# A change to a kernel

A Trainium2 kernel in raw Bass. Each change is traced through the code before it is run; then its result is given, and at the end why.

## The inputs

From the reference program:

~~~python
D_MODEL = 1024
BATCH = 1
SEQ = 128
DEPTH = 2
DEC_BATCH = 1
DEC_SEQ = 512
PAST_LEN = 256
GRID_W = 64
MIX_WIDTH = D_MODEL
ATT_WIDTH = MIX_WIDTH // 2
CONV_WIDTH = MIX_WIDTH - ATT_WIDTH
N_ATT_HEADS = 4
V_HEAD_DIM = ATT_WIDTH // N_ATT_HEADS
QK_HEAD_DIM = V_HEAD_DIM // 2
N_CONV_GROUPS = 8
CONV_K = 3
ROPE_BASE = 10000.0
D_FF = 2816
N_EXPERTS = 8
TOP_K = 2
D_FF_EXPERT = 1408
N_DENSE = (DEPTH + 1) // 2
N_MOE = DEPTH // 2
N_MOD = 6
Q_BLOCK = 128
NORM_EPS = 1e-6
IN_COLS = 3 * ATT_WIDTH + 3 * CONV_WIDTH
kernel_name = 'hybrid_diffattn_shortconv_prefix_dit_step'
_drawn_inputs = setup_inputs
def setup_inputs(seed: int = 0) -> dict:
    key = jax.random.key(seed)
    ks = jax.random.split(key, 21)
    f32 = jnp.float32
    def nrm(k, shape, s):
        return jax.random.normal(k, shape, f32) * s
    return {
        'x_prompt': nrm(ks[0], (BATCH, SEQ, D_MODEL), 1.0),
        'x_sample': nrm(ks[1], (DEC_BATCH, DEC_SEQ, D_MODEL), 1.0),
        'cache_k': nrm(ks[2], (DEC_BATCH, DEPTH, PAST_LEN, N_ATT_HEADS, 2, QK_HEAD_DIM), 1.0),
        'cache_v': nrm(ks[3], (DEC_BATCH, DEPTH, PAST_LEN, N_ATT_HEADS, V_HEAD_DIM), 1.0),
        'c': nrm(ks[4], (DEC_BATCH, D_MODEL), 1.0),
        'c_ctx': nrm(ks[5], (D_MODEL,), 1.0),
        'w_ada': nrm(ks[6], (DEPTH, D_MODEL, N_MOD * D_MODEL), 0.5 * D_MODEL ** -0.5),
        'b_ada': nrm(ks[7], (DEPTH, N_MOD * D_MODEL), 0.01),
        'norm_mix_g': 1.0 + nrm(ks[8], (DEPTH, D_MODEL), 0.02),
        'norm_ffn_g': 1.0 + nrm(ks[9], (DEPTH, D_MODEL), 0.02),
        'w_in': nrm(ks[10], (DEPTH, D_MODEL, IN_COLS), D_MODEL ** -0.5),
        'lambda_qk': nrm(ks[11], (DEPTH, 4, QK_HEAD_DIM), 0.1),
        'subln_g': 1.0 + nrm(ks[12], (DEPTH, V_HEAD_DIM), 0.02),
        'conv_w': nrm(ks[13], (DEPTH, CONV_K, CONV_WIDTH), CONV_K ** -0.5),
        'w_out': nrm(ks[14], (DEPTH, MIX_WIDTH, D_MODEL), MIX_WIDTH ** -0.5),
        'w_gu_dense': nrm(ks[15], (N_DENSE, D_MODEL, 2 * D_FF), D_MODEL ** -0.5),
        'w_down_dense': nrm(ks[16], (N_DENSE, D_FF, D_MODEL), D_FF ** -0.5),
        'w_router': nrm(ks[17], (N_MOE, D_MODEL, N_EXPERTS), D_MODEL ** -0.5),
        'w_gu_moe': nrm(ks[18], (N_MOE, N_EXPERTS, D_MODEL, 2 * D_FF_EXPERT), D_MODEL ** -0.5),
        'w_down_moe': nrm(ks[19], (N_MOE, N_EXPERTS, D_FF_EXPERT, D_MODEL), D_FF_EXPERT ** -0.5),
        'final_g': 1.0 + nrm(ks[20], (D_MODEL,), 0.02),
    }
def setup_inputs(seed=0):
    import zlib
    import numpy as np
    out = dict(_drawn_inputs(seed))
    spreads = {}
    factors = {'norm_mix_g': 2.804,
     'norm_ffn_g': 3.576,
     'subln_g': 24.885,
     'final_g': 8.812,
     'cache_k': 8.0,
     'cache_v': 8.0}
    for name, (base, spread) in spreads.items():
        noise = np.random.default_rng([zlib.crc32(name.encode()), seed]).standard_normal(out[name].shape)
        drawn = base * np.exp(spread * noise) if base else spread * noise
        out[name] = __import__('jax').numpy.asarray(drawn.astype(out[name].dtype))
    for name, factor in factors.items():
        out[name] = (out[name] * factor).astype(out[name].dtype)
    return out
~~~

## The kernel

This version passes the check below. Parts that the changes do not touch are left out, as marked.

~~~python
from contextlib import ExitStack
import concourse.bass as bass
from concourse import mybir
P = 128
D = 1024
KB = D // P
CTX, LAT, PAST = 128, 512, 256
T = CTX + LAT
HALF = T // 2
TT = T // P
NKEY = LAT + PAST
KCOLS = T + PAST
KT = KCOLS // P
LAYERS = 2
HEADS, QK, VH = 4, 64, 128
CONV_BLOCKS = 4
EXPERTS = 8
CAP = 208
ROUNDS = -(-T // CAP)
ST = -(-CAP // P)
ROWS = [min(P, CAP - P * _i) for _i in range(ST)]
FF = 1408
FB = FF // P
EPS = 1e-6
CHUNK = 8 * P
RAW, SPLIT = 6, 3
ADA_CH, IN_CH, OUT_CH, UNIT_CH = 48, 24, 8, 33
LAM_INIT = [0.8 - 0.6 * 2.718281828459045 ** (-0.3 * l) for l in range(LAYERS)]
SWAP = [(i + 16) % 32 for i in range(32)]
F32 = mybir.dt.float32
F32R = mybir.dt.float32r
U32 = mybir.dt.uint32
I32 = mybir.dt.int32
ALU = mybir.AluOpType
ACT = mybir.ActivationFunctionType
AX = mybir.AxisListType.X
SEGMENTS = [(0, slice(0, CTX), slice(0, CTX), 0), (0, slice(CTX, HALF), slice(CTX, HALF), 1),
            (1, slice(0, HALF), slice(HALF, T), 1)]
TOKENS_OF = [(slice(0, CTX), 0), (slice(CTX, T), 1)]
def unit_groups():
    groups = []
    for c in range(2 * FB):
        groups.append((c, c, True, True, [(i, i) for i in range(KB)]))
    pieces = [(d, k) for d in range(KB) for k in range(FB)]
    for c in range(FB):
        part = [(i, *pieces[8 * c + i]) for i in range(8)]
        for d in sorted({p[1] for p in part}):
            mine = [(i, k) for i, dd, k in part if dd == d]
            groups.append((2 * FB + c, 2 * FB + d, mine[0][0] == 0, mine[-1][1] == FB - 1, mine))
    return groups
UNIT = unit_groups()
EXPERT = [("gather", i, i, None) for i in range(2)] + [("turn", i, 2 + i, None) for i in range(ST)] \
    + [("scatter", d, 4 + d, None) for d in range(KB)] + [("gu", c, 12 + c, c) for c in range(2 * FB)] \
    + [("down", k, 34, 2 * FB + k) for k in range(FB)]
EXPERT_BLOCKS = 36
EXPERT_OPERANDS = 2 + FB + ST
MORE = (ROUNDS - 1) * EXPERTS
LAST_E = EXPERTS - 1
FAR = 65536.0
def main_items():
    out = [("idx", 0, 0), ("tr", 0, 0), ("tr", 0, 1)]
    for e in range(EXPERTS):
        for c in range(2 * FB):
            out.append(("gu", e, c))
            if e < LAST_E and c == 13:
                out.append(("idx", e + 1, 0))
            if e == LAST_E and c in (5, 6):
                out.append(("turn", e, c - 5))
            if e == LAST_E and 7 <= c < 7 + TT:
                out.append(("comb", e, c - 7))
            if e == LAST_E and 13 <= c < 13 + KB:
                out.append(("mix", e, c - 13))
        if e < LAST_E:
            out += [("tr", e + 1, 0), ("tr", e + 1, 1)]
        out += [("down", e, k) for k in range(FB)]
    return out
def main_plan():
    rows, q, g, n = [], 0, 0, 0
    for kind, e, i in main_items():
        if kind == "comb":
            rows.append((kind, e, i, None, None, None))
            continue
        c = n if kind in ("gu", "down") else None
        rows.append((kind, e, i, q, g if kind != "down" else g - (2 if i else 0), c))
        q += 1
        g += (2 if i == 0 else 0) if kind == "down" else 1
        n += c is not None
    return rows, q, g, n
MAIN, MAIN_Q, MAIN_G, MAIN_N = main_plan()
LO_BASE = [0]
for _e in range(EXPERTS):
    LO_BASE.append(LO_BASE[-1] + 2 + FB + (ST if _e == LAST_E else 0))
ADA_FIRST = [("rows", 0, 0), ("rows", 0, 1), ("rows", 1, 0), ("turn", 0, 0), ("norm", 0, 0), ("rows", 1, 1),
             ("spread", 0, 0), ("turn", 1, 0)]
ADA_BLOCK = {("rows", 0): 0, ("rows", 1): 1, ("turn", 0): 2, ("turn", 1): 3, ("norm", 0): 4, ("spread", 0): 4}
QUAD = 4
def mingle(items, groups, allowed):
    ada = [("rows", g, q) for g in groups for q in range(2)]
    spots = [i for i in range(len(items)) if allowed(i)]
    at = {}
    for n, row in enumerate(ada):
        i = n * len(spots) // len(ada)
        at.setdefault(spots[i], []).append(("ada",) + row)
        if row[2] == 1:
            at.setdefault(spots[min(i + 1, len(spots) - 1)], []).append(("ada", "turn", row[1], 0))
    out = []
    for i, item in enumerate(items):
        out.append(item)
        out += at.get(i, [])
    return out
DENSE = mingle([("unit", u, i) for u in range(2) for i in range(len(UNIT))], range(5, 9),
               lambda i: i > 1 and i % len(UNIT) < 2 * FB)
IN_KINDS = [("k", j) for j in range(4)] + [("q", j) for j in range(4)] + [("v", j) for j in range(4)] \
    + [("gc", j) for j in range(4)] + [("xin", j) for j in range(4)] + [("gb", j) for j in range(4)]
IN_SEQ = {l: [] for l in range(LAYERS)}
for _c, (_kind, _j) in enumerate(IN_KINDS):
    for _l in range(LAYERS):
        IN_SEQ[_l].append((_kind, _j))
        if _kind == "gc":
            IN_SEQ[_l].append(("turn", _j))
IN_SEQ[0] = mingle(IN_SEQ[0], range(2, 5), lambda i: i > 0)
IN_SEQ[1] = mingle(IN_SEQ[1], range(9, 12), lambda i: i > 0)
def numbered(seq):
    out, c = [], 0
    for item in seq:
        has = item[0] == "unit" and UNIT[item[2]][2] or item[0] not in ("turn", "unit", "ada")
        out.append((item, c if has else None))
        c += has
    return out, c
def blocks_of(seq):
    at, count, out = {}, 0, []
    for item in seq:
        key = item if item[0] == "ada" else (item[1], UNIT[item[2]][1])
        if key not in at:
            at[key] = count
            count += 1
        out.append(at[key])
    return out, count
IN_ITEMS = {l: numbered(IN_SEQ[l]) for l in range(LAYERS)}
DENSE_ITEMS = numbered(DENSE)
DENSE_BLOCKS = blocks_of(DENSE)
# ... lines 142 to 160 left out
AT = plan()
NORM_AT = [(0, ADA_FIRST.index(("norm", 0, 0)), ADA_BLOCK["norm", 0]), AT[0, "norm2"], AT[1, "norm1"],
           AT[1, "norm2"], AT["final"]]
SPREAD_AT = [ADA_FIRST.index(("spread", 0, 0))] + [_at[1] + 1 for _at in NORM_AT[1:]]
ROWS_AT = [AT[0, "ada"][1] + ADA_FIRST.index(("rows", 0, 0))] + [
    AT[_l, _stage][1] + _i for _l, _stage, _seq in ((0, "in", IN_SEQ[0]), (0, "ffn", DENSE), (1, "in", IN_SEQ[1]))
    for _i, _item in enumerate(_seq) if _item[:2] == ("ada", "rows")]
ROWS_FIRST = [AT[0, "ada"][1] + ADA_FIRST.index(("rows", _g, _q)) for _g in range(2) for _q in range(2)]
STEPS = [(h, t, 0, CTX) if t == 0 else (h, t, CTX, NKEY) for h in range(HEADS) for t in range(TT)]
NS = len(STEPS)
def tails(i):
    return sum(nk > 512 for _, _, _, nk in STEPS[:i + 1])
TAILS = tails(NS - 1)
def hybrid_step(nc, xT, condT, ada_w, in_w, out_w, gu_w, down_w, router_w, b_ada, g_mix, g_ffn, g_fin, lam_qk,
                subln, conv_w, kcT, vc, cos, sin, ident, iota, below, moe_down_w, y, newk, newv):
    with ExitStack() as ctx:
        def sb(name, shape, dt=F32, c=ctx):
            return c.enter_context(nc.sbuf_tensor(name, shape, dt))
        def sem(name):
            return ctx.enter_context(nc.semaphore(name))
# ... lines 181 to 233 left out
        before = sb("before", [P, TT + 1, EXPERTS])
# ... lines 235 to 265 left out
        with ExitStack() as ffn:
            act_hi = sb("act_hi", [P, FB, T], F32R, c=ffn)
            act_lo = sb("act_lo", [P, FB, T], F32R, c=ffn)
        with ExitStack() as moe:
            with ExitStack() as hs:
                hraw = sb("hraw", [P, KB, T], c=hs)
                lgT = sb("lgT", [EXPERTS, T], c=hs)
            hg = sb("hg", [P, KB, 2, CAP], F32R, c=moe)
            ea_hi = sb("ea_hi", [P, FB, CAP], F32R, c=moe)
            ea_lo = sb("ea_lo", [P, FB, CAP], F32R, c=moe)
            sel = sb("sel", [P, TT, CAP], F32R, c=moe)
            selT = sb("selT", [P, 2, ST, T], F32R, c=moe)
            hst = sb("hst", [P, 2, D], c=moe)
            with ExitStack() as rows_:
                gx = sb("gx", [P, ST, D], c=rows_)
                ey = sb("ey", [P, ST, D], c=rows_)
            ey_hi = sb("ey_hi", [P, ST, D], F32R, c=moe)
            ey_lo = sb("ey_lo", [P, ST, D], F32R, c=moe)
        ht_hi = a_hi[:].rearrange("p a b -> p (a b)").rearrange("p (t d) -> p t d", t=TT)
        ht_lo = a_lo[:].rearrange("p a b -> p (a b)").rearrange("p (t d) -> p t d", t=TT)
        ps = ctx.enter_context(nc.psum_tensor("ps", [P, 4, 2, 512], F32))
        S = ps[:, 0:3].rearrange("p a b c -> p a (b c)")
        PT = ps[:, 3].rearrange("p b c -> p (b c)")[:, 0:NKEY]
        OT = ps[:, 3, 1, NKEY - 512:512].rearrange("p (a b) -> p a b", a=2)
        raw_full = [sem(f"raw_full{i}") for i in range(RAW)]
        hi_done = sem("hi_done")
        lo_done = sem("lo_done")
        mm_done = sem("mm_done")
        blk_free = sem("blk_free")
        cond_in = sem("cond_in")
        consts_in = sem("consts_in")
        late_in = sem("late_in")
        x_in = [sem(f"x_in{kb}") for kb in range(KB)]
        cache_in = [sem(f"cache_in{l}") for l in range(LAYERS)]
        ones_set = sem("ones_set")
        dve_step = sem("dve_step")
        cs_clear = sem("cs_clear")
        fold_ready = sem("fold_ready")
        ada_full = sem("ada_full")
        pro_full = [sem(f"pro_full{i}") for i in range(3)]
        cs_ready = sem("cs_ready")
        mod_ready = sem("mod_ready")
        x_new = sem("x_new")
        sq_done = sem("sq_done")
        ss_add = sem("ss_add")
        root_done = sem("root_done")
        diag_ready = sem("diag_ready")
        att_diag = sem("att_diag")
        xn_done = sem("xn_done")
        h_done = sem("h_done")
        ahi_done = sem("ahi_done")
        alo_done = sem("alo_done")
        kq_raw = sem("kq_raw")
        kq_ready = sem("kq_ready")
        vt_ready = sem("vt_ready")
        gcx_ready = sem("gcx_ready")
        conv_ready = sem("conv_ready")
        vtok_ready = sem("vtok_ready")
        row_done = sem("row_done")
        lam_sum = sem("lam_sum")
        lam_exp = sem("lam_exp")
        scores_done = sem("scores_done")
        max_done = sem("max_done")
        exp_done = sem("exp_done")
        comb_done = sem("comb_done")
        scores_even = sem("scores_even")
        tr_done = sem("tr_done")
        tr_tail = sem("tr_tail")
        pt_tail = sem("pt_tail")
        pt_ready = sem("pt_ready")
        pv_done = sem("pv_done")
        att_ready = sem("att_ready")
        att_sq = sem("att_sq")
        att_root = sem("att_root")
        att_norm = sem("att_norm")
        silu_done = sem("silu_done")
        gate_sum = sem("gate_sum")
        up_sum = sem("up_sum")
        gate_part = sem("gate_part")
        up_part = sem("up_part")
        t_done = sem("t_done")
        dv_ready = sem("dv_ready")
        ev_ready = sem("ev_ready")
        lgT_ready = sem("lgT_ready")
        mask_ready = sem("mask_ready")
        most_ready = sem("most_ready")
        gates_set = sem("gates_set")
        gates_hi = sem("gates_hi")
        gates_ready = sem("gates_ready")
        ht_done = sem("ht_done")
        ht_out = sem("ht_out")
        tok_set = sem("tok_set")
        tok_hi = sem("tok_hi")
        tok_ready = sem("tok_ready")
        slots_ready = sem("slots_ready")
        gx_in = sem("gx_in")
        ey_ready = sem("ey_ready")
        ey_free = sem("ey_free")
        yg_out = sem("yg_out")
        zeroed = sem("zeroed")
        places_ready = sem("places_ready")
        early_in = sem("early_in")
        late_rows = sem("late_rows")
        weighed = sem("weighed")
        comb_ready = sem("comb_ready")
        hst_in = sem("hst_in")
        hst_hi = sem("hst_hi")
        hst_lo = sem("hst_lo")
        rcol_set = sem("rcol_set")
        rank_moved = sem("rank_moved")
        sel_ready = sem("sel_ready")
        selT_ready = sem("selT_ready")
        gslot_ready = sem("gslot_ready")
        yblk = sem("yblk")
        out_done = sem("out_done")
        k_out = sem("k_out")
        v_out = sem("v_out")
        FC0 = 2 * FB
        h_rows = nc.dram_tensor("h_rows", (T, D), F32, kind="Internal").ap()
        y_rows = nc.dram_tensor("y_rows", (LAST_E * CAP, D), F32, kind="Internal").ap()
        block = ctx.enter_context(nc.Block())
        count = 0
        operand = {}
        for l in range(LAYERS):
            for what, k in (("h1", KB), ("cat", KB), ("h2", KB), ("act", 2 * FB if l % 2 == 0 else 0)):
                if l % 2 and what == "h2":
                    k = 0
                operand[l, what] = count
                count += k
        @block.sync
        def _(sp):
            def load(n, src, it=0, per=0):
                if n >= RAW:
                    sp.wait_ge(lo_done, n - RAW + 1 + per * it)
                sp.dma_start(raw[:, n % RAW, :], src).then_inc(raw_full[n % RAW], 16)
            def load_cache(l):
                sp.dma_start(kT[:, :, T:KCOLS], kcT[l]).then_inc(cache_in[l], 16)
                sp.dma_start(vtok[:, TT:KT, :], vc[l]).then_inc(cache_in[l], 16)
            def quad(l, grp, q):
                return ada_w[l, KB * grp + QUAD * q:KB * grp + QUAD * (q + 1)].rearrange("c p d -> p c d")
            def load_rows(u, l, grp, q):
                sp.wait_ge(mm_done, ROWS_AT[u - 1] + 1)
                sp.dma_start(ada_raw[:], quad(l, grp, q)).then_inc(ada_full, 16)
            sp.dma_start(cond[:], condT).then_inc(cond_in, 16)
            sp.dma_start(ada_raw[:], quad(0, 0, 0)).then_inc(ada_full, 16)
            for dst, src in ((bada, b_ada), (idn, ident), (gmix, g_mix)):
                sp.dma_start(dst[:], src).then_inc(consts_in, 16)
            for kb in range(KB):
                sp.dma_start(x[:, kb, :], xT[:, kb, :]).then_inc(x_in[kb], 16)
                if kb == KB // 2 - 1:
                    sp.dma_start(ada_pro[:, 0], quad(0, 0, 1)).then_inc(pro_full[0], 16)
            for q in range(2):
                sp.dma_start(ada_pro[:, 1 + q], quad(0, 1, q)).then_inc(pro_full[1 + q], 16)
            n, u = 0, 1
            late = [(gffn, g_ffn), (gfin, g_fin), (subg, subln), (convw, conv_w), (cos_s, cos), (sin_s, sin),
                    (wr, router_w), (iot, iota), (bel, below), (lq, lam_qk.partition_broadcast(P))]
            for l in range(LAYERS):
                w = 0
                for item, c in IN_ITEMS[l][0]:
                    if c == RAW:
                        if l == 0:
                            sp.wait_ge(mm_done, ROWS_FIRST[-1] + 1)
                            for dst, src in late:
                                sp.dma_start(dst[:], src).then_inc(late_in, 16)
                        else:
                            sp.wait_ge(pv_done, l * NS)
                            sp.wait_ge(mm_done, AT[l, "norm1"][1])
                        load_cache(l)
                    if item[:2] == ("ada", "rows"):
                        load_rows(u, item[2] // 6, item[2] % 6, item[3])
                        u += 1
                    elif c is not None:
                        load(n, in_w[l, w])
                        n, w = n + 1, w + 1
                for c in range(OUT_CH):
                    load(n, out_w[l, c])
                    n += 1
                sp.wait_ge(kq_raw, 8 * l + 4)
                sp.dma_start(newk[l], kT[:, :, 0:CTX]).then_inc(k_out, 16)
                sp.wait_ge(vt_ready, 4 * (l + 1))
                sp.dma_start(newv[l], vT[:, :, 0:CTX]).then_inc(v_out, 16)
                if l % 2 == 0:
                    sp.wait_ge(alo_done, operand[l, "cat"] + KB)
                    for item, c in DENSE_ITEMS[0]:
                        if item[:2] == ("ada", "rows"):
                            load_rows(u, item[2] // 6, item[2] % 6, item[3])
                            u += 1
                        elif c is not None:
                            half, cc = item[1], UNIT[item[2]][0]
                            load(n, gu_w[2 * FB * half + cc] if cc < 2 * FB else down_w[half, cc - 2 * FB])
                            n += 1
                else:
                    def experts(first):
                        with sp.Fori(0, EXPERTS // 2) as it:
                            for c in range(2, 2 * UNIT_CH + 2):
                                u, cc = c // UNIT_CH, c % UNIT_CH
                                e = 2 * it + u
                                src = gu_w[2 * FB * (2 + e) + cc] if cc < 2 * FB else moe_down_w[e, cc - 2 * FB]
                                load(n + c, src, first + it, 2 * UNIT_CH)
                    for c in range(MAIN_N + 2):
                        e, cc = c // UNIT_CH, c % UNIT_CH
                        if c == RAW:
                            for t in range(TT):
                                sp.wait_ge(ht_done, t + 1)
                                sp.dma_start(h_rows[t * P:(t + 1) * P, :], ht[:, t, :]).then_inc(ht_out, 16)
                        load(n + c, gu_w[2 * FB * (2 + e) + cc] if cc < 2 * FB else moe_down_w[e, cc - 2 * FB])
                    n += MAIN_N
                    sp.wait_ge(most_ready, 1)
                    with sp.If(sp.value_load(most_i[0:1, 0:1], min_val=0, max_val=T) > CAP):
                        for t in range(TT):
                            if t >= 2:
                                sp.wait_ge(hst_lo, t - 1)
                            sp.dma_start(hst[:, t % 2, :], h_rows[t * P:(t + 1) * P, :]).then_inc(hst_in, 16)
                        with sp.Fori(0, ROUNDS - 1) as r:
                            experts(EXPERTS // 2 * r)
            for kb in range(KB):
                sp.wait_ge(yblk, kb + 1)
                sp.dma_start(y[:, kb], x[:, kb, :]).then_inc(out_done, 16)
            sp.wait_ge(out_done, 16 * KB)
            sp.wait_ge(k_out, 16 * LAYERS)
            sp.wait_ge(v_out, 16 * LAYERS)
        @block.tensor
        def _(pe):
            def open_block(g, it=0, per=0):
                if g >= 4:
                    pe.wait_ge(blk_free, g - 3 + per * it)
            def product(out, wsl, opnd_hi, opnd_lo, first, last):
                s, i = wsl
                whi = w_hi[:, s, i * P:(i + 1) * P]
                wlo = w_lo[:, s, i * P:(i + 1) * P]
                for w, o, f, e in ((whi, opnd_hi, first, False), (whi, opnd_lo, False, False),
                                   (wlo, opnd_hi, False, last)):
                    for hf in range(2):
                        ins = nc.tensor.matmul(out[:, hf, 0:HALF], w, o[:, hf * HALF:(hf + 1) * HALF],
                                               start=f, stop=e)
                return ins
            def project_out(l, opnd):
                n0, q0, g0 = AT[l, "out"]
                order = [4, 5, 6, 7, 0, 1, 2, 3]
                two_blocks([(n0, g0), (n0 + 1, g0 + 1)], opnd, order, HEADS, KB)
                for c in range(2, OUT_CH):
                    pe.wait_ge(lo_done, n0 + c + 1)
                    open_block(g0 + c)
                    for j, k in enumerate(order):
                        ins = product(ps[:, (g0 + c) % 4], ((n0 + c) % SPLIT, k), a_hi[:, k, :], a_lo[:, k, :],
                                      j == 0, j == KB - 1)
                    ins.then_inc(mm_done, 1)
            def sums_of(g, col, parts):
                for t in range(TT):
                    for squares in parts:
                        ins = nc.tensor.matmul(ps[:, g % 4, 0, col + t:col + t + 1], squares[:, t * P:(t + 1) * P],
                                               ones[:, 0:1], start=squares is parts[0], stop=squares is parts[-1])
                ins.then_inc(mm_done, 1)
            def spread(g, d):
                for hf in range(2):
                    ins = nc.tensor.matmul(ps[:, g % 4, hf, 0:HALF], ones[:], d[:, hf * HALF:(hf + 1) * HALF],
                                           start=True, stop=True)
                ins.then_inc(mm_done, 1)
            def norm_sums(i):
                n0, q0, g0 = NORM_AT[i]
                open_block(g0)
                pe.wait_ge(ss_add, KB * (i + 1))
                sums_of(g0, 0, [ss[:], sq[:, (KB - 1) % 2, :]])
            def norm_spread(i):
                pe.wait_ge(diag_ready, i + 1)
                spread(NORM_AT[i][2], diag[:].rearrange("p t c -> p (t c)"))
            def weigh_conditions(src, g, q, first, last):
                for hf in range(2):
                    for j in range(QUAD):
                        ins = nc.tensor.matmul(ps[32 * j:32 * (j + 1), g % 4, hf, :], cs[:, QUAD * q + j, :],
                                               src[:, j, hf * 512:(hf + 1) * 512], start=first, stop=last)
                ins.then_inc(mm_done, 1)
            def turn_rows(g, count):
                pe.wait_ge(row_done, count)
                open_block(g)
                for j in range(KB):
                    ins = nc.tensor.matmul(ps[:, g % 4, 0, 2 * j:2 * j + 2], mrow[:, j * P:(j + 1) * P], fold[:],
                                           start=True, stop=True)
                ins.then_inc(mm_done, 1)
            def two_blocks(blocks, opnd, order, j0=0, j1=KB):
                if j0 == 0:
                    for n, g in blocks:
                        pe.wait_ge(lo_done, n + 1)
                        open_block(g)
                for j in range(j0, j1):
                    k = order[j]
                    pe.wait_ge(alo_done, opnd + j + 1)
                    for n, g in blocks:
                        ins = product(ps[:, g % 4], (n % SPLIT, k), a_hi[:, k, :], a_lo[:, k, :], j == 0, j == KB - 1)
                        if j == KB - 1:
                            ins.then_inc(mm_done, 1)
            pe.wait_ge(ones_set, 1)
            for l in range(LAYERS):
                if l == 0:
                    n0, q0, g0 = AT[l, "ada"]
                    pe.wait_ge(cs_ready, 1)
                    for kind, grp, q in ADA_FIRST:
                        g = g0 + ADA_BLOCK[kind, grp]
                        if (kind, grp, q) == ("rows", 0, 0):
                            pe.wait_ge(ada_full, 16)
                            weigh_conditions(ada_raw, g, q, True, False)
                        elif kind == "rows":
                            pe.wait_ge(pro_full[2 * grp + q - 1], 16)
                            weigh_conditions(ada_pro[:, 2 * grp + q - 1], g, q, q == 0, q == 1)
                        elif kind == "norm":
                            norm_sums(0)
                        elif kind == "spread":
                            norm_spread(0)
                        else:
                            pe.wait_ge(fold_ready, 1)
                            turn_rows(g, grp + 1)
                    u = 1
                else:
                    norm_sums(2 * l)
                    norm_spread(2 * l)
                n0, q0, g0 = AT[l, "in"]
                two_blocks([(n0, g0), (n0 + 1, g0 + 1)], operand[l, "h1"], list(range(KB)))
                for b, (item, c) in enumerate(IN_ITEMS[l][0]):
# ... lines 584 to 630 left out
                def weigh_values(i):
                    h, t, k0, nk = STEPS[i]
                    pe.wait_ge(pt_ready, l * NS + i + 1)
                    for j in range(nk // P):
                        ins = nc.tensor.matmul(OT[:, i % 2, :], vtok[:, k0 // P + j, h * VH:(h + 1) * VH],
                                               pT[:, i % 2, j * P:(j + 1) * P], start=(j == 0), stop=(j == nk // P - 1))
                    ins.then_inc(pv_done, 1)
                def turn_weights(i, j0, j1, done):
                    for j in range(j0, j1):
                        ins = nc.tensor.transpose(PT[:, j * P:(j + 1) * P], pr[:, i % 2, 0, j * P:(j + 1) * P], idn[:])
                    ins.then_inc(done, 1)
# ... lines 642 to 739 left out
                    def scatter(g, d, u, j=0, per=None):
                        for st_ in range(ST):
                            rows = slice(0, ROWS[st_])
                            for part in (ey_hi, ey_lo):
                                for hf in range(2):
                                    ins = nc.tensor.matmul(ps[:, g % 4, hf, 0:HALF], part[rows, st_, d * P:(d + 1) * P],
                                                           selT[rows, u, st_, hf * HALF:(hf + 1) * HALF],
                                                           start=(st_ == 0 and part is ey_hi),
                                                           stop=(st_ == ST - 1 and part is ey_lo))
                        ins.then_inc(mm_done, 1)
# ... lines 750 to 772 left out
                    def turn_slots(slot, i, e):
                        slots = slice(i * P, i * P + ROWS[i])
                        for t in range(TT):
                            nc.tensor.transpose(ps[0:ROWS[i], slot, t // 4, (t % 4) * P:(t % 4 + 1) * P],
                                                sel[:, t, slots].bitcast(F32), idn[:])
                        for t in range(TT):
                            ins = nc.tensor.matmul(ps[0:ROWS[i], slot, 1, 256:258], sel[:, t, slots],
                                                   grouped[:, t, e, :], start=(t == 0), stop=(t == TT - 1))
                        return ins
# ... lines 782 to 869 left out
                    def experts(first):
                        with pe.Fori(0, EXPERTS // 2) as it:
                            for u in range(2):
                                expert(u, it, first + it)
# ... lines 874 to 890 left out
        def _(act):
            def split_hi(n, q, it=0, pern=0, perq=0):
                s = n % SPLIT
                act.wait_ge(raw_full[n % RAW], 16 * (n // RAW + 1) + 16 * (pern // RAW) * it)
                if q > 0:
                    act.wait_ge(mm_done, q + perq * it)
                nc.scalar.activation(w_hi[:, s, :], raw[:, n % RAW, :], ACT.Copy).then_inc(hi_done, 1)
            def square(i, kb, dst_sem=sq_done):
                m = KB * i + kb
                if i == 0:
                    act.wait_ge(x_in[kb], 16)
                else:
                    act.wait_ge(x_new, KB * (i - 1) + kb + 1)
                if m >= 2:
                    act.wait_ge(ss_add, m - 1)
                nc.scalar.activation(sq[:, m % 2, :], x[:, kb, :], ACT.Square).then_inc(dst_sem, 1)
            def root(i, width):
                n0, q0, g0 = NORM_AT[i]
                act.wait_ge(mm_done, q0 + 1)
                nc.scalar.activation(rms[:, 0, :], ps[:, g0 % 4, 0, 0:TT], ACT.Sqrt,
                                     bias=eps[:, 0:1], scale=1.0 / width).then_inc(root_done, 1)
# ... lines 912 to 928 left out
            def take_rows(grp, g0):
                nc.scalar.activation(mrow.rearrange("p (a b) -> p a b", a=2),
                                     ps[:, (g0 + ADA_BLOCK["rows", grp]) % 4, :, :], ACT.Copy).then_inc(row_done, 1)
# ... lines 932 to 934 left out
            for l in range(LAYERS):
# ... lines 936 to 975 left out
                def exponentials(m):
                    i, s = m // 2, m % 2
                    nk = STEPS[i][3]
                    act.wait_ge(max_done, 2 * l * NS + m + 1)
                    if i >= 2:
                        act.wait_ge(tr_done, l * NS + i - 1)
                    nc.scalar.activation(pr[:, i % 2, s, 0:nk], S[:, m % 3, 0:nk], ACT.Exp,
                                         bias=nbias[:, m % 4:m % 4 + 1], accum_out=rsum[:, i % 2, s:s + 1])\
                        .then_inc(exp_done, 1)
                def take_output(i):
                    h, t, _, _ = STEPS[i]
                    act.wait_ge(pv_done, l * NS + i + 1)
                    nc.scalar.activation(att[:, h, t * P:(t + 1) * P], OT[:, i % 2, :], ACT.Copy).then_inc(att_ready, 1)
                def take_transposed(i):
                    nk = STEPS[i][3]
                    if i >= 2:
                        act.wait_ge(pv_done, l * NS + i - 1)
                    if nk > 512:
                        act.wait_ge(tr_tail, TAILS * l + tails(i))
                        nc.scalar.activation(pT[:, i % 2, 512:nk], PT[:, 512:nk], ACT.Copy).then_inc(pt_tail, 1)
                    act.wait_ge(tr_done, l * NS + i + 1)
                    nc.scalar.activation(pT[:, i % 2, 0:min(nk, 512)], PT[:, 0:min(nk, 512)], ACT.Copy)\
                        .then_inc(pt_ready, 1)
# ... lines 999 to 1009 left out
                def square_head(h):
                    act.wait_ge(att_ready, l * NS + (h + 1) * TT)
                    if h >= 2:
                        act.wait_ge(mm_done, AT[l, "sub"][1] + h - 1)
                    nc.scalar.activation(sq[:, h % 2, :], att[:, h, :], ACT.Square).then_inc(att_sq, 1)
# ... lines 1015 to 1059 left out
                else:
# ... lines 1061 to 1072 left out
                    def slots_of(slot, u, i):
                        rows = slice(0, ROWS[i])
                        nc.scalar.activation(selT[rows, u, i, 0:512], ps[rows, slot, 0, :], ACT.Copy)
                        nc.scalar.activation(selT[rows, u, i, 512:T], ps[rows, slot, 1, 0:T - 512], ACT.Copy)
                        nc.scalar.activation(gsl[rows, u, i, :], ps[rows, slot, 1, 256:258], ACT.Copy)\
                            .then_inc(selT_ready, 1)
                    def gathered(slot, i):
                        nc.scalar.activation(
                            hg[:, 4 * i:4 * i + 4, 0, :].rearrange("p (a k) c -> p a k c", a=2),
                            ps[:, slot, :, 0:2 * CAP].rearrange("p a (k c) -> p a k c", k=2), ACT.Copy)\
                            .then_inc(ahi_done, 1)
                    def outputs_hi(g, u):
                        for st_ in range(ST):
                            rows = slice(0, ROWS[st_])
                            nc.scalar.activation(ey_hi[rows, st_, :].rearrange("p (a b) -> p a b", a=2),
                                                 ps[rows, (g + st_) % 4], ACT.Copy,
                                                 scale=gslot[rows, u, st_:st_ + 1]).then_inc(ahi_done, 1)
                    def main_expert():
                        before_q = 0
                        for kind, e, i, q, g, c in MAIN:
                            if c is not None:
                                split_hi(n0 + c + 2, q0 + before_q)
                                before_q = q + 1
                            if g is not None:
                                slot = (g0 + g) % 4
                            f, done = i // 2, e * FB + i // 2 + 1
                            if kind == "tr":
                                act.wait_ge(mm_done, q0 + q + 1)
                                gathered(slot, i)
                            elif kind == "turn":
                                act.wait_ge(mm_done, q0 + q + 1)
                                slots_of(slot, 1, i)
                            elif kind == "comb":
                                if i == 0:
                                    act.wait_ge(early_in, 16 * 2 * TT)
                                    act.wait_ge(late_rows, 16 * 2 * TT)
                                nc.scalar.activation(yab[:, 0, i, :], yab[:, 0, i, :], ACT.Copy, scale=g1[:, i:i + 1])\
                                    .then_inc(weighed, 1)
                            elif kind == "gu" and i % 2 == 0:
                                act.wait_ge(mm_done, q0 + q + 1)
                                act.wait_ge(t_done, FC0 + done - 2)
                                nc.scalar.activation(st[:, f % 2, 0:CAP], ps[:, slot, 0, CAP:2 * CAP], ACT.Copy)\
                                    .then_inc(gate_part, 1)
                            elif kind == "gu":
                                act.wait_ge(gate_sum, done)
                                nc.scalar.activation(st[:, f % 2, CAP:2 * CAP], st[:, f % 2, 0:CAP], ACT.Silu)\
                                    .then_inc(silu_done, 1)
                                if f:
                                    nc.scalar.activation(ea_hi[:, f - 1, :], tt[:, (f - 1) % 2, 0:CAP], ACT.Copy)\
                                        .then_inc(ahi_done, 1)
                                act.wait_ge(mm_done, q0 + q + 1)
                                nc.scalar.activation(tt[:, f % 2, CAP:2 * CAP], ps[:, slot, 0, CAP:2 * CAP], ACT.Copy)\
                                    .then_inc(up_part, 1)
                                if f == FB - 1:
                                    act.wait_ge(t_done, FC0 + done)
                                    nc.scalar.activation(ea_hi[:, f, :], tt[:, f % 2, 0:CAP], ACT.Copy).then_inc(ahi_done, 1)
                            elif kind == "down" and i == FB - 1:
                                act.wait_ge(mm_done, q0 + q + 1)
                                if e < LAST_E:
                                    if e:
                                        act.wait_ge(yg_out, 16 * ST * e)
                                    nc.scalar.activation(ey[:, 0, :].rearrange("p (a b) -> p a b", a=2), ps[:, slot],
                                                         ACT.Copy).then_inc(ey_ready, 1)
                                else:
                                    act.wait_ge(gslot_ready, 1)
                                    outputs_hi(g0 + g, 1)
                    mn, mq, mg = AT[l, "more"]
                    def expert(u, it, now):
                        nn, qq, gg = mn + u * UNIT_CH, mq + u * len(EXPERT), mg + u * EXPERT_BLOCKS
                        pern, perq = 2 * UNIT_CH, 2 * len(EXPERT)
                        ff = FC0 + EXPERTS * FB + u * FB
                        for j, (kind, i, b, c) in enumerate(EXPERT):
                            if c is not None:
                                split_hi(nn + c + 2, qq + j, now, pern, perq)
                            slot = (gg + b) % 4
                            if kind == "gather":
                                act.wait_ge(mm_done, qq + j + 1 + perq * now)
                                gathered(slot, i)
                            elif kind == "turn":
                                act.wait_ge(mm_done, qq + j + 1 + perq * now)
                                slots_of(slot, u, i)
                            elif kind == "gu" and i % 2 == 0:
                                f = i // 2
                                act.wait_ge(mm_done, qq + j + 1 + perq * now)
                                act.wait_ge(t_done, ff + f - 1 + 2 * FB * now)
                                nc.scalar.activation(st[:, f % 2, 0:CAP], ps[:, slot, 0, CAP:2 * CAP], ACT.Copy)\
                                    .then_inc(gate_part, 1)
                            elif kind == "gu":
                                f = i // 2
                                act.wait_ge(gate_sum, EXPERTS * FB + u * FB + f + 1 + 2 * FB * now)
                                nc.scalar.activation(st[:, f % 2, CAP:2 * CAP], st[:, f % 2, 0:CAP], ACT.Silu)\
                                    .then_inc(silu_done, 1)
                                if f:
                                    nc.scalar.activation(ea_hi[:, f - 1, :], tt[:, (f - 1) % 2, 0:CAP], ACT.Copy)\
                                        .then_inc(ahi_done, 1)
                                act.wait_ge(mm_done, qq + j + 1 + perq * now)
                                nc.scalar.activation(tt[:, f % 2, CAP:2 * CAP], ps[:, slot, 0, CAP:2 * CAP], ACT.Copy)\
                                    .then_inc(up_part, 1)
                                if f == FB - 1:
                                    act.wait_ge(t_done, ff + f + 1 + 2 * FB * now)
                                    nc.scalar.activation(ea_hi[:, f, :], tt[:, f % 2, 0:CAP], ACT.Copy).then_inc(ahi_done, 1)
                            elif kind == "down" and i == FB - 1:
                                act.wait_ge(mm_done, qq + j + 1 + perq * now)
                                act.wait_ge(gslot_ready, 1 + u + 1 + 2 * now)
                                outputs_hi(gg + 34, u)
                    def experts(first):
                        with act.Fori(0, EXPERTS // 2) as it:
                            for u in range(2):
                                expert(u, it, first + it)
                    main_expert()
                    act.wait_ge(most_ready, 1)
                    with act.If(act.value_load(most_i[0:1, 0:1], min_val=0, max_val=T) > CAP):
                        for t in range(TT):
                            act.wait_ge(hst_in, 16 * (t + 1))
                            nc.scalar.activation(ht_hi[:, t, :], hst[:, t % 2, :], ACT.Copy).then_inc(hst_hi, 1)
                        with act.Fori(0, ROUNDS - 1) as r:
                            experts(EXPERTS // 2 * r)
                for kb in range(KB - 1 if l == 0 else 0, KB):
                    square(2 * l + 2, kb)
            root(4, D)
        @block.gpsimd
        def _(pool):
            nc.gpsimd.memset(ones[:], 1.0).then_inc(ones_set, 1)
            nc.gpsimd.memset(eps[:], EPS).then_inc(ones_set, 1)
            nc.gpsimd.memset(gsl[:], 0.0).then_inc(ones_set, 1)
            def fetch_rows(e):
                pool.wait_ge(slots_ready, e + 1)
                for st_ in range(ST):
                    nc.gpsimd.indirect_dma_start(
                        gx[0:ROWS[st_], st_, :], None, h_rows,
                        bass.IndirectOffsetOnAxis(ap=slot_row[0:ROWS[st_], st_:st_ + 1], axis=0),
                        bounds_check=T - 1, oob_is_err=False).then_inc(gx_in, 16)
            def put_rows(e):
                pool.wait_ge(ey_ready, ST * (e + 1))
                for st_ in range(ST):
                    r0 = e * CAP + st_ * P
                    nc.gpsimd.dma_start(y_rows[r0:r0 + ROWS[st_], :], ey[0:ROWS[st_], st_, :]).then_inc(yg_out, 16)
            def fetch_outputs(places, experts, done):
                for t in range(TT):
                    for o in range(2):
                        if 2 * t + o == 5:
                            pool.wait_ge(done, 16 * (2 * t + o))
                        nc.gpsimd.indirect_dma_start(
                            yab[:, o, t, :], None, y_rows[0:experts * CAP, :],
                            bass.IndirectOffsetOnAxis(ap=places[:, o, t:t + 1], axis=0),
                            bounds_check=experts * CAP - 1, oob_is_err=False).then_inc(done, 16)
            for i in range(5):
                if i == 4:
                    pool.wait_ge(ht_out, 16 * TT)
                    fetch_rows(0)
                    fetch_rows(1)
                    nc.gpsimd.memset(yab[:], 0.0).then_inc(zeroed, 1)
                    for e in range(LAST_E):
                        put_rows(e)
                        if e + 2 < EXPERTS:
                            fetch_rows(e + 2)
                        if e == LAST_E - 2:
                            pool.wait_ge(places_ready, 1)
                            pool.wait_ge(zeroed, 1)
                            pool.wait_ge(yg_out, 16 * ST * (e + 1))
                            fetch_outputs(early, LAST_E - 1, early_in)
                    pool.wait_ge(yg_out, 16 * ST * LAST_E)
                    pool.wait_ge(early_in, 16 * 2 * TT)
                    fetch_outputs(late, LAST_E, late_rows)
                for kb in range(KB):
                    m = KB * i + kb
                    pool.wait_ge(sq_done, m + 1)
                    if kb == 0:
                        if i:
                            pool.wait_ge(mm_done, NORM_AT[i - 1][1] + 1)
                        nc.gpsimd.tensor_copy(ss[:], sq[:, m % 2, :]).then_inc(ss_add, 1)
                    elif kb == KB - 1:
                        pool.wait_ge(ss_add, m)
                        pool.sem_inc(ss_add, 1)
                    else:
                        pool.wait_ge(ss_add, m)
                        nc.gpsimd.tensor_tensor(ss[:], ss[:], sq[:, m % 2, :], ALU.add).then_inc(ss_add, 1)
        @block.vector
        def _(dve):
            chain = [0]
            def link(ins):
                chain[0] += 1
                ins.then_inc(dve_step, 1)
                dve.wait_ge(dve_step, chain[0])
            def split_lo(n, it=0, pern=0):
                s = n % SPLIT
                dve.wait_ge(hi_done, n + 1 + pern * it)
                nc.vector.tensor_tensor(w_lo[:, s, :], raw[:, n % RAW, :], w_hi[:, s, :].bitcast(F32), ALU.subtract)\
                    .then_inc(lo_done, 1)
            def lo_part(dst, full, hi, done):
                dve.wait_ge(ahi_done, done)
                nc.vector.tensor_tensor(dst, full, hi.bitcast(F32), ALU.subtract).then_inc(alo_done, 1)
            def reciprocal_root(i):
                dve.wait_ge(root_done, i + 1)
                link(nc.vector.reciprocal(rms[:, 0, :], rms[:, 0, :]))
                diagonal(diag[:], 0).then_inc(diag_ready, 1)
            def diagonal(dst, h):
                return nc.vector.tensor_tensor(dst, idn[:].unsqueeze(1).broadcast_to([P, TT, P]),
                                               rms[:, h, :].unsqueeze(2).broadcast_to([P, TT, P]), ALU.mult)
            def halves(a):
                return a.rearrange("p (a b) -> p a b", a=2)
            def norm(i, opnd):
                if i:
                    reciprocal_root(i)
                g = NORM_AT[i][2]
                dve.wait_ge(mm_done, SPREAD_AT[i] + 1)
                for kb in range(KB):
                    if kb >= 2:
                        dve.wait_ge(h_done, KB * i + kb - 1)
                    nc.vector.tensor_tensor(halves(st[:, kb % 2, :]), halves(x[:, kb, :]), ps[:, g % 4, :, 0:HALF],
                                            ALU.mult).then_inc(xn_done, 1)
                    if kb == KB - 1:
                        dve.wait_ge(xn_done, KB * (i + 1))
                        dve.sem_inc(blk_free, 1)
                    if kb and i != 3:
                        lo_part(a_lo[:, kb - 1, :], tt[:, (kb - 1) % 2, :], a_hi[:, kb - 1, :], opnd + kb)
                if i != 3:
                    lo_part(a_lo[:, KB - 1, :], tt[:, (KB - 1) % 2, :], a_hi[:, KB - 1, :], opnd + KB)
            def residual(l, g, gate, d, x_sem=None):
                for n, (hf, cols, toks, c) in enumerate(SEGMENTS):
                    ins = nc.vector.scalar_tensor_tensor(x[:, d, toks], ps[:, g % 4, hf, cols],
                                                         mods[:, l, gate * KB + d, c:c + 1], x[:, d, toks],
                                                         op0=ALU.mult, op1=ALU.add)
                ins.then_inc(blk_free, 1)
                if x_sem is not None:
                    dve.wait_ge(blk_free, g + 1)
                    dve.sem_inc(x_sem, 1)
# ... lines 1300 to 1326 left out
            def lambda_sums(l):
                link(nc.vector.tensor_tensor(lp[:, 0:QK], lq[:, l, 0:QK], lq[:, l, QK:2 * QK], ALU.mult))
                link(nc.vector.tensor_tensor(lp[:, QK:], lq[:, l, 2 * QK:3 * QK], lq[:, l, 3 * QK:], ALU.mult))
                nc.vector.tensor_reduce(lsum[:, l, :], lp[:].rearrange("p (a b) -> p a b", a=2), AX, ALU.add)\
                    .then_inc(lam_sum, 1)
                link(nc.vector.tensor_scalar(subgs[:, l:l + 1], subg[:, l:l + 1], 1.0 - LAM_INIT[l], None,
                                             ALU.mult))
            def token_numbers():
                link(nc.vector.tensor_tensor(lp[:], iot[:, 0:P], idn[:], ALU.mult))
                link(nc.vector.tensor_reduce(pcol[:], lp[:], AX, ALU.add))
                nc.vector.tensor_scalar(tokf[:], iot[:, 0:TT], float(P), pcol[:, 0:1], ALU.mult, ALU.add)\
                    .then_inc(tok_set, 1)
# ... lines 1339 to 1343 left out
            for l in range(LAYERS):
# ... lines 1345 to 1419 left out
                def row_max(m):
                    if m >= 2 * NS:
                        return
                    dve.wait_ge(scores_done if m % 2 else scores_even, l * NS + m // 2 + 1)
                    nc.vector.tensor_reduce(nbias[:, m % 4:m % 4 + 1], S[:, m % 3, 0:STEPS[m // 2][3]], AX, ALU.max,
                                            negate=True).then_inc(max_done, 1)
# ... lines 1426 to 1500 left out
                else:
                    rn, rq, rg = AT[l, "route"]
                    def token_rows(b):
                        dve.wait_ge(ht_done, (0 if b == 1 else b - 2) + 1)
                        dve.sem_inc(blk_free, 1)
# ... lines 1506 to 1554 left out
                    def selection(e, count):
                        nc.vector.tensor_copy(rcol[:], rank[:, :, e]).then_inc(rcol_set, 1)
                        dve.wait_ge(rcol_set, count + 1)
                        for t in range(TT):
                            ins = nc.vector.tensor_scalar(sel[:, t, :], iot[:], rcol[:, t:t + 1], None, ALU.is_equal)
                        ins.then_inc(sel_ready, 1)
                    def gathered_lo(slot, i, done):
                        dve.wait_ge(ahi_done, done)
                        four = slice(4 * i, 4 * i + 4)
                        nc.vector.tensor_tensor(
                            hg[:, four, 1, :].rearrange("p (a k) c -> p a k c", a=2),
                            ps[:, slot, :, 0:2 * CAP].rearrange("p a (k c) -> p a k c", k=2),
                            hg[:, four, 0, :].bitcast(F32).rearrange("p (a k) c -> p a k c", a=2),
                            ALU.subtract).then_inc(alo_done, 1)
                        dve.wait_ge(alo_done, done)
                        dve.sem_inc(blk_free, 1)
                    def slot_gates(u):
                        nc.vector.tensor_tensor(gslot[:, u, :], gsl[:, u, :, 0], gsl[:, u, :, 1], ALU.add)\
                            .then_inc(gslot_ready, 1)
# ... lines 1574 to 1726 left out
                    def experts(first):
                        with dve.Fori(0, EXPERTS // 2) as it:
                            for u in range(2):
                                expert(u, it, first + it)
                    selection(0, 0)
                    main_expert()
                    with dve.If(dve.value_load(most_i[0:1, 0:1], min_val=0, max_val=T) > CAP):
                        for t in range(TT):
                            dve.wait_ge(hst_hi, t + 1)
                            nc.vector.tensor_tensor(ht_lo[:, t, :], hst[:, t % 2, :], ht_hi[:, t, :].bitcast(F32),
                                                    ALU.subtract).then_inc(hst_lo, 1)
                        nc.vector.tensor_scalar(rank[:], rank[:], float(CAP), None, ALU.subtract).then_inc(rank_moved, 1)
# ... lines 1739 to 1761 left out
def kernel(**inputs):
# ... lines 1763 to 1765 left out
    def arr(a):
        return np.ascontiguousarray(a)
    def cols(w):
        *lead, k, n = w.shape
        w = w.reshape(*lead, k // P, P, n // P, P)
        r = len(lead)
        return arr(w.transpose(*range(r), r + 2, r + 1, r, r + 3)).reshape(*lead, n // P, P, k)
    I = {k: np.asarray(v) for k, v in inputs.items()}
# ... lines 1774 to 1792 left out
    def feat(a):
        a = a.reshape(*a.shape[:-1], -1, P)
        return arr(np.moveaxis(a, -1, 0))
# ... lines 1796 to 1817 left out
    args = [nc.dram_tensor(n, a.shape, mybir.dt.from_np(a.dtype), kind="ExternalInput").ap()
            for n, a in arrays.items()]
    outs = [("y", (P, KB, T)), ("newk", (LAYERS, P, HEADS, CTX)), ("newv", (LAYERS, P, HEADS, CTX))]
    args += [nc.dram_tensor(n, s, F32, kind="ExternalOutput").ap() for n, s in outs]
# ... lines 1822 to 1828 left out
~~~

## The check

Each version is built for the chip and then run in the instruction-level simulator with its race detector on. The run must end, and the outputs must be finite and agree with the reference within bounds. A version can fail by a data race, a semaphore race, a deadlock, NaN or inf, wrong values, a read of memory that it has not written, or a refusal by the build. The simulator fills memory that was never written with NaN and refuses most reads of bytes that still belong to an earlier tile.

## Change 1, to the kernel above

~~~diff
--- before.py
+++ after.py
@@ -15,7 +15,7 @@
 HEADS, QK, VH = 4, 64, 128
 CONV_BLOCKS = 4
 EXPERTS = 8
-CAP = 208
+CAP = 144
 ROUNDS = -(-T // CAP)
 ST = -(-CAP // P)
 ROWS = [min(P, CAP - P * _i) for _i in range(ST)]
~~~

### Trace

1. The diff has one hunk: `CAP = 208` becomes `CAP = 144`. Derived constants: `ROUNDS = -(-640 // 144)` goes 4 to 5, `ST` stays 2, `ROWS` goes [128, 80] to [128, 16], `MORE` goes 24 to 32. Touched: `hg`, `ea_hi`/`ea_lo`, `sel`, the column ranges in `st`, `tt` and PSUM, `y_rows`, the DMA row counts, and the test `most_i > CAP`.

2. Space. `sel` per partition is 5·144·4 = 2880 B against 4160, `hg` is 8·2·144·4 = 9216 against 13312, and `ea_hi` is 11·144·4 = 6336 against 9152. Everything sized by CAP shrinks, so no limit is approached.

3. Shapes. `gathered` reads `ps[:, slot, :, 0:2 * CAP]`, 288 of 512 columns in each of two banks. `turn_slots` for i=1 uses `slots = slice(128, 144)` and writes `ps[0:16, ...]`, start partition 0. `scatter` uses `rows = slice(0, 16)` for both operands, so they match. `iot[:, 0:P]` needs 128 columns, which 144 should still cover if the iota input follows CAP; its construction is left out.

4. DRAM rows. `put_rows(e)` with st_=1 writes from e·144+128 for 16 rows, ending at 144(e+1). The last, e=6, ends at 1008 = 7·144, the size of `y_rows`. `fetch_outputs` bounds are 864−1 and 1008−1. The rows tile without a gap or overlap.

5. Does the branch outcome change? With T=640, TOP_K=2 and 8 experts there are 1280 assignments, mean 160 per expert. Some expert must hold at least 160, so `most_i > 144` holds if `most_i` is the largest count, as its name and use imply. At 208 the branch was not forced; near the mean it would often be skipped. Now all engines enter the `If` body, and its synchronisation is exercised.

6. Body on sync, t=0 and t=1: no wait, since `if t >= 2` guards `sp.wait_ge(hst_lo, t - 1)`. Two loads go out back to back into `hst[:, 0]` and `hst[:, 1]`, both with `.then_inc(hst_in, 16)`. From t=2 on, the load waits for `hst_lo` 1, then 2, 3.

7. Body on act: `act.wait_ge(hst_in, 16 * (t + 1))`, then a copy of `hst[:, t % 2, :]` into `ht_hi`. For t=0 the wait is for 16. Can the increments of load 1 meet it? Both loads are in flight on one counter. The Trainium skill's DMA page says a DMA's semaphore is raised by engines that finish independently, that completion is not FIFO per issuing engine, and that two DMAs in flight sharing one semaphore can pass an intermediate wait before the first has landed. Nothing printed separates load 0 from load 1, so the value 16 may come from either or a mix.

8. Does another wait close it? Load 2 waits `hst_lo >= 1`, which follows act's copy of t=0, so it comes after the doubtful wait. For t=1 the wait is 32; load 2 may already be in flight once `hst_lo` is 1, so 32 can be met by load 0 plus load 2. A middle trip, t=3, has the same shape with loads 3 and 4. At t=4 the wait is for 80, the total, and is sound. Slot reuse is closed by `hst_lo`, but the arrival of each slot is not.

9. Comparison with the always-run code: `raw_full` is one semaphore per slot, `x_in` one per kb, `pro_full` one per buffer. `fetch_outputs` waits at `2 * t + o == 5` for 80 when exactly five DMAs were issued. Partial waits with later DMAs in flight are avoided in these printed cases; `hst_in` is the exception.

10. The round loop: `Fori(0, ROUNDS - 1)` runs r=0..3 with `experts(4 * r)`. `raw_full` advances 16·(66 // 6) = 176 per iteration of `it`, exact since 66 is divisible by 6 and by SPLIT = 3. `load` waits `lo_done` at n−5+66·it. These counts agree. `expert` on tensor and vector, `places`, and `plan` are left out, so their counts stay open.

11. Weighing: space, shapes and DRAM bounds close. The newly forced branch meets an intermediate wait on `hst_in` with two loads outstanding, at its very first wait and before any overflow expert runs. The same spot is also a data hazard on `hst`, but the ambiguous wait is the root and should be reported first. The forecast is a semaphore race; the leftover doubt is whether the detector treats loads on one queue as ordered.

Verdict before the run: it fails with a semaphore race (chance of passing: 20 in 100).

### Result

The version failed with a semaphore race.

~~~text
SemaphoreRace: Activation (I-19373) waits for semaphore $196 hst_in >= 16, which can be met by SP (I-942) (incremented it to 16) and also by SP (I-943) (incremented it to 32): on hardware the wait may pass after either.
~~~

## Why change 1 failed

Another version passed the same check. Against the failing version:

~~~diff
--- before.py
+++ after.py
@@ -368,7 +368,7 @@
         late_rows = sem("late_rows")
         weighed = sem("weighed")
         comb_ready = sem("comb_ready")
-        hst_in = sem("hst_in")
+        hst_in = [sem(f"hst_in{i}") for i in range(2)]
         hst_hi = sem("hst_hi")
         hst_lo = sem("hst_lo")
         rcol_set = sem("rcol_set")
@@ -475,7 +475,7 @@
                         for t in range(TT):
                             if t >= 2:
                                 sp.wait_ge(hst_lo, t - 1)
-                            sp.dma_start(hst[:, t % 2, :], h_rows[t * P:(t + 1) * P, :]).then_inc(hst_in, 16)
+                            sp.dma_start(hst[:, t % 2, :], h_rows[t * P:(t + 1) * P, :]).then_inc(hst_in[t % 2], 16)
                         with sp.Fori(0, ROUNDS - 1) as r:
                             experts(EXPERTS // 2 * r)
             for kb in range(KB):
@@ -1183,7 +1183,7 @@
                     act.wait_ge(most_ready, 1)
                     with act.If(act.value_load(most_i[0:1, 0:1], min_val=0, max_val=T) > CAP):
                         for t in range(TT):
-                            act.wait_ge(hst_in, 16 * (t + 1))
+                            act.wait_ge(hst_in[t % 2], 16 * (t // 2 + 1))
                             nc.scalar.activation(ht_hi[:, t, :], hst[:, t % 2, :], ACT.Copy).then_inc(hst_hi, 1)
                         with act.Fori(0, ROUNDS - 1) as r:
                             experts(EXPERTS // 2 * r)
~~~

The sync engine fills `hst` with `.then_inc(hst_in, 16)` on one semaphore. Only `if t >= 2` holds a load back, so loads 0 and 1 are outstanding together. Act's first `act.wait_ge(hst_in, 16 * (t + 1))` asks for 16, which either load's completion can supply. The message names exactly this: SP I-942 or SP I-943, against Activation I-19373.

These lines also stand in the passing kernel, inside `If(... > CAP)`. With 640 tokens, top 2 and 8 experts, the mean is 160 per expert, so the fullest expert has at least 160. That forces the branch at 144. At 208 it was evidently skipped, an inference from that version's pass.

The repair gives each slot its own semaphore, with waits `16 * (t // 2 + 1)`: 16, 32, 48 on slot 0 and 16, 32 on slot 1. Load 2 waits for `hst_lo` 1, which follows the copy of row 0 and hence its wait, so each semaphore has at most one load in flight. This is a cure.

The deciding rule is on the Trainium skill's DMA page, and the message agrees: a shared semaphore's intermediate value does not say which bytes landed, and stale reads were seen on trn2 in such a case. On a chip act could copy a partly loaded `hst` slot. This kernel was not run on one.

The trace in hindsight. The forecast was right. Step 7 decided it, with step 5 showing why the branch becomes live and step 8 showing that `hst_lo` orders slot reuse but not arrival. One claim in step 5 is false: "all engines enter the `If` body" does not hold, because the `@block.gpsimd` function is printed whole and has no `If`. The forecast does not rest on that claim, since sync and act both have the `If`. Recounted: `ROUNDS` 5, `MORE` 32, `y_rows` 1008 rows, 176 per iteration of `it` on `raw_full`, and loads 2, 3, 4 waiting for `hst_lo` 1, 2, 3.

The data hazard on `hst` noted in step 11 is absent from the passing version, whose per-slot waits order each copy. The result settles step 11's doubt: the detector does not treat the completions of these two loads as ordered. Step 5 rested on the name `most_i`, and step 3 on the unprinted iota input; the other version's pass bears out that 144 builds. Step 10's unprinted overflow code is covered only by that pass.

To carry over. When a changed capacity makes a formerly skipped runtime branch execute, check each intermediate DMA wait inside it: if a second load on the same semaphore is ordered neither after the wait nor after the loads that the wait counts, the count does not identify which load landed.
